# A change to a kernel

A Trainium2 kernel in Tile. Each change is traced through the code before it is run; then its result is given, and at the end why.

## The inputs

From the reference program:

~~~python
D_MODEL = 1024
BATCH = 1
SEQ = 256
DEPTH = 1
GRID_W = 64
CTX_LEN = 256
ATT_HEADS = 8
ATT_KV_HEADS = 2
ATT_GROUP = ATT_HEADS // ATT_KV_HEADS
ATT_HEAD_DIM = 64
ATT_WIDTH = ATT_HEADS * ATT_HEAD_DIM
ATT_KV_WIDTH = ATT_KV_HEADS * ATT_HEAD_DIM
WINDOW = 128
BLOCK = 128
ROPE_BASE = 10000.0
HG_WIDTH = D_MODEL // 2
HG_EXPAND = 128
HG_HEADS = HG_WIDTH // HG_EXPAND
CHUNK = 64
D_FF = 2816
N_MOD = 9
IN_WIDTH = ATT_WIDTH + 2 * ATT_KV_WIDTH + 5 * HG_WIDTH + 2 * D_MODEL
EPS = 1e-6
NEG_INF = -1e30
DEPTH_2 = 2
Q_BLOCK = 128
NEG_INF_2 = -1e30
LN_EPS = 1e-5
RMS_EPS = 1e-6
MLA_HEADS = 4
MLA_Q_RANK = 256
MLA_KV_RANK = 128
MLA_NOPE = 64
MLA_ROPE = 32
MLA_V = 64
ROPE_THETA = 10000.0
SB_HEADS = 4
SB_DIM = 64
SW_Q_HEADS = 8
SW_KV_HEADS = 2
SW_DIM = 64
SW_WINDOW = 128
DF_HEADS = 4
DF_DIM = 32
DF_VDIM = 2 * DF_DIM
A_WIDTH = MLA_HEADS * MLA_V
B_WIDTH = SB_HEADS * SB_DIM
C_WIDTH = SW_Q_HEADS * SW_DIM
D_WIDTH = DF_HEADS * DF_VDIM
N_BRANCH = 4
N_EXPERTS = 32
TOP_K = 2
def setup_inputs(seed=0):
    out = dict(first_inputs(seed))
    for name, value in second_inputs(seed + 1).items():
        if name != "x":
            out[name + "_2"] = value
    return out
def setup_inputs(seed=0):
    import zlib
    import numpy as np
    out = dict(_drawn_inputs(seed))
    spreads = {}
    factors = {'norm_pre': 3.391,
     'norm_post': 3.667,
     'attn_sink': 8.0,
     'hgrn_lb_fwd': 4.74,
     'hgrn_lb_bwd': 3.657,
     'hgrn_norm': 4.477,
     'mla_q_norm_2': 8.0,
     'mla_kv_norm_2': 8.0,
     'sw_sinks_2': 7.076,
     'df_lq1_2': 5.989,
     'df_lk1_2': 4.456,
     'df_lq2_2': 8.0,
     'df_lk2_2': 8.0,
     'df_subln_2': 8.0,
     'b_gate_2': 8.0,
     'ln1_b_2': 2.895,
     'ln2_b_2': 3.519}
    for name, (base, spread) in spreads.items():
        noise = np.random.default_rng([zlib.crc32(name.encode()), seed]).standard_normal(out[name].shape)
        drawn = base * np.exp(spread * noise) if base else spread * noise
        out[name] = __import__('jax').numpy.asarray(drawn.astype(out[name].dtype))
    for name, factor in factors.items():
        out[name] = (out[name] * factor).astype(out[name].dtype)
    return out
~~~

## The kernel

This version passes the check below. Parts that the changes do not touch are left out, as marked.

~~~python
import math
from collections import deque
from contextlib import ExitStack
import numpy as np
import concourse.bass as bass
import concourse.tile as tile
from concourse import mybir
FT = mybir.dt.float32
FR = mybir.dt.float32r
I32 = mybir.dt.int32
AF = mybir.ActivationFunctionType
OP = mybir.AluOpType
AX = mybir.AxisListType
PSUM = bass.MemoryType.PSUM
D = 1024
DT = 8
S = 256
FF = 2816
FT_N = 22
CAP = 32
# ... lines 21 to 27 stand in the diff
        self.nc = nc
        self.seq = []
        self.free = {"raw": deque(), "split": deque()}
        self.loaded = self.ready = self.taken = 0
        self.raw, self.parts, self.held, self.out = {}, {}, {}, []
        self.names = 0
        self.end = {}
    def add(self, ap, split=True, end=None):
        self.add_units([ap[i] for i in range(ap.shape[0])], split, end)
    def add_units(self, aps, split=True, end=None):
        self.seq += [(a, split) for a in aps]
        if end:
            self.end[end] = len(self.seq)
    def slots(self, kind, pool, n, until=None, **tag):
        for _ in range(n):
            self.free[kind].append((pool, f"{kind}{self.names}", self.end[until] if until else 1 << 30, tag))
            self.names += 1
# ... lines 45 to 51 left out
    def _give(self, i):
        kind, slot = self.held.pop(i)
        self.free[kind].append(slot)
    def _load(self):
        while self.loaded < len(self.seq):
            i = self.loaded
            slot = self._slot("raw", i)
# ... lines 59 to 62 left out
            self.raw[i] = t
            self.held[i] = ("raw", slot)
            self.loaded += 1
    def _prepare(self):
        nc = self.nc
        self._load()
        while self.ready < self.loaded:
            i = self.ready
            if self.seq[i][1]:
                slot = self._slot("split", i)
# ... lines 73 to 75 left out
                lo = slot[0].tile([128, 1024], FR, name=slot[1] + "l", **slot[3])
# ... lines 77 to 91 left out
    def more(self, out=None):
# ... lines 93 to 97 left out
def build(tc, A, out):
    nc = tc.nc
    es = ExitStack()
    V, SC, PE, GP = nc.vector, nc.scalar, nc.tensor, nc.gpsimd
    E = es.enter_context
    const = E(tc.tile_pool(name="const", bufs=1))
    psum = E(tc.tile_pool(name="psum", bufs=4, space=PSUM))
    st = Weights(nc)
    def pmm(tag="mm"):
        return psum.tile([128, 512], FT, name=tag, tag=tag, bufs=4)
# ... lines 108 to 111 left out
    def add(o, a, b):
        tt(o, a, b, OP.add)
    def copy_act(o, a):
        SC.activation(o, a, AF.Copy)
    def split(hi, lo, x):
        SC.activation(hi, x, AF.Copy)
        V.tensor_tensor(out=lo, in0=x, in1=hi, op=OP.subtract)
    def mm3(o, lh, ll, rh, rl, first, last):
        PE.matmul(o, lhsT=lh, rhs=rh, start=first, stop=False)
        PE.matmul(o, lhsT=lh, rhs=rl, start=False, stop=False)
        PE.matmul(o, lhsT=ll, rhs=rh, start=False, stop=last)
    def rsqrt(pool, v, n):
        t = pool.tile([128, n], I32, name="rs_t", bufs=2)
        y = pool.tile([128, n], FT, name="rs_y", bufs=4)
        w = pool.tile([128, n], FT, name="rs_w", bufs=2)
        V.tensor_scalar(t, v.bitcast(I32), 1, None, op0=OP.logical_shift_right)
        V.tensor_scalar(y.bitcast(I32), t, -1.0, float(0x5F3759DF), op0=OP.mult, op1=OP.add)
        for _ in range(3):
            V.scalar_tensor_tensor(w, y, -0.5, v, op0=OP.mult, op1=OP.mult)
            V.tensor_tensor(out=w, in0=w, in1=y, op=OP.mult)
            V.scalar_tensor_tensor(y, w, 1.5, y, op0=OP.add, op1=OP.mult)
        return y
# ... lines 134 to 136 left out
        V.tensor_scalar(t, v.bitcast(I32), 1, None, op0=OP.logical_shift_right)
# ... lines 138 to 145 left out
    GP.dma_start(out=cols, in_=A["cols"])
    ident = const.tile([128, 128], FT, name="ident")
    GP.dma_start(out=ident, in_=A["ident"])
    X = const.tile([128, 2, D], FT, name="X")
# ... lines 150 to 157 left out
    st.end["first"] = len(st.seq)
    own = Weights(nc)
    own.add(A["w_mod"][0:18], False)
# ... lines 161 to 165 left out
    for j in range(2, FT_N):
# ... lines 167 to 169 left out
        if j in (8, 19):
            st.end[f"in{j}"] = len(st.seq)
# ... lines 172 to 183 left out
    for d in range(DT):
# ... lines 185 to 188 left out
    st.add(A["w_out"], end="mixer")
    st.add(A["f2_in"])
    st.add(A["f2_out"], end="ffn2")
    for l in range(2):
        for n in ("ta", "fm_sw", "tb", "fm_df", "fm_sb", "fm_kr", "mla"):
            if n == "ta":
                st.add(A[n][l][0:2], "pool")
                st.add(A[n][l][2:])
            else:
                st.add(A[n][l])
# ... lines 199 to 208 stand in the diff
    st.slots("split", spl.enter_context(tc.tile_pool(name="splitp", bufs=1)), 2, "merge0")
    b1 = ExitStack()
    p1 = b1.enter_context(tc.tile_pool(name="p1", bufs=1))
    sel = p1.tile([128, 2], FT, name="sel")
    GP.dma_start(out=sel, in_=A["sel"])
    for i in range(2):
        SC.dma_start(out=X[:, i, :], in_=A["x"][i * 128:(i + 1) * 128, :])
    pc = ExitStack()
    pC = pc.enter_context(tc.tile_pool(name="pC", bufs=1, side="right"))
    C = pC.tile([128, 2, D], FT, name="C")
    for i in range(2):
        SC.dma_start(out=C[:, i, :], in_=A["ctx"][i * 128:(i + 1) * 128, :])
    tok = [X[:, 0, :], X[:, 1, :], C[:, 0, :], C[:, 1, :]]
    f = ExitStack()
    pf = f.enter_context(tc.tile_pool(name="pf", bufs=1))
    st.slots("raw", pf, 4, "first", tag="hid2", bufs=12)
    st.slots("split", pf, 4, "first", tag="hid2", bufs=12)
    st.more()
    OC, OCC, OB, OPRE, OPOST = 0, 8, 16, 88, 112
    scT = p1.tile([128, DT, 32], FT, name="scT")
# ... lines 229 to 233 left out
    def ada_step(n, half, tag="ax"):
        if half == 0:
            ada_P[n] = pmm(tag)
        P = ada_P[n]
        for u in (2 * half, 2 * half + 1):
# ... lines 239 to 244 left out
        st.more()
        if half == 0:
# ... lines 247 to 252 left out
        V.tensor_tensor(out=mod[:, 4 * n:4 * n + 4, :], in0=P2[:, 0:8].rearrange("p (a b) -> p a b", b=2),
                        in1=cols[:, OB + 4 * n:OB + 4 * n + 4, None].to_broadcast([128, 4, 2]), op=OP.add)
# ... lines 255 to 265 left out
    def bcast_rows(dst, c, scale=1.0):
# ... lines 267 to 272 left out
    def gate_rows(pool, i, r, w):
# ... lines 274 to 276 left out
        G = pool.tile([128, D], FT, name="G", bufs=1)
        bcast_rows(G, c, ROOT)
        return G
    def diagonal(pool, c):
        d = pool.tile([128, 128], FT, name="diag", bufs=3)
        SC.activation(d, ident, AF.Copy, scale=c)
        return d
# ... lines 284 to 290 left out
    def tile_T(x, emit, scale=None):
        for h in range(2):
            P = pmm("ax")
            P4 = P.rearrange("p (a b) -> p a b", a=4)
            for b in range(4):
                PE.matmul(P4[:, b, :], lhsT=x[:, 512 * h + 128 * b:512 * h + 128 * b + 128],
                          rhs=ident if scale is None else scale, start=True, stop=True)
            emit(4 * h, P4)
    def affine(o, p, g, b, act):
        if act:
            SC.activation(o, p, AF.Identity, bias=b, scale=g)
        else:
            V.tensor_scalar(o, p, g, b, op0=OP.mult, op1=OP.add)
    def affine_T(pool, x, i, dst, g, b, scale):
        sl = slice(128 * i, 128 * i + 128)
        def emit(d0, P):
            h = pool.tile([128, 4, 128], FT, name="h32t", bufs=2)
            for c in range(4):
                affine(h[:, c, :], P[:, c, :], g(d0 + c), b(d0 + c), d0 == 0)
            hi, lo = (dst[k][:, d0:d0 + 4, sl] for k in ("hi", "lo"))
# ... lines 311 to 316 left out
    def normed(pool, x, bufs=2):
        ss = pool.tile([128, 1], FT, name="ss", bufs=4)
        y = pool.tile([128, D], FT, name="xn", bufs=bufs)
        SC.activation(y, x, AF.Square, accum_out=ss)
        V.tensor_scalar(ss, ss, D * 1e-6, None, op0=OP.add)
        r = rsqrt1(pool, ss)
        V.tensor_scalar(y, x, r, None, op0=OP.mult)
# ... lines 324 to 335 left out
                GP.tensor_scalar(dst["hi"][:, d, :], h, 1.0, None, op0=OP.mult)
            else:
                V.tensor_copy(dst["hi"][:, d, :], h)
            V.tensor_tensor(out=dst["lo"][:, d, :], in0=h, in1=dst["hi"][:, d, :], op=OP.subtract)
        transposed_rows(ys, emit)
    class Post:
        def __init__(self, pool, x, G, y=None):
            self.pool, self.x, self.G = pool, x, G
            self.y = pool.tile([128, D], FT, name="py", bufs=2) if y is None else y
            self.sum_to = y is not None
            self.ss = pool.tile([128, 2], FT, name="pss", bufs=4)
        def half(self, h, P):
            sl = slice(512 * h, 512 * h + 512)
            y = self.y[:, sl]
            if self.sum_to:
                V.tensor_tensor(out=y, in0=P, in1=y, op=OP.add)
                P = y
            scr = self.pool.tile([128, 512], FT, name="pscr", bufs=1)
            SC.activation(scr, P, AF.Square, accum_out=self.ss[:, h:h + 1])
            (GP if self.sum_to else V).tensor_tensor(out=y, in0=P, in1=self.G[:, sl], op=OP.mult)
# ... lines 356 to 363 left out
    xT = [pf.tile([128, 2, 512], FT, name="xT", tag="Y", bufs=4) for _ in range(DT // 2)]
    ys = [normed(pf, t, 4) for t in tok]
    def rows_of(r):
        def keep(d, P):
            (copy_act if d % 2 else V.tensor_copy)(xT[d // 2][:, d % 2, 256 * r:256 * r + 256], P[:, :256])
# ... lines 369 to 381 left out
                GP.tensor_scalar(hT["hi"][:, d, :], xd, 1.0, None, op0=OP.mult)
            else:
                copy_act(hT["hi"][:, d, :], xd)
            V.tensor_tensor(out=hT["lo"][:, d, :], in0=xd, in1=hT["hi"][:, d, :], op=OP.subtract)
# ... lines 386 to 392 left out
        P = []
# ... lines 394 to 403 left out
        V.tensor_tensor(out=hd, in0=P[1][:, :n], in1=g, op=OP.mult)
# ... lines 405 to 418 left out
    P = [pmm() for _ in range(4)]
# ... lines 420 to 426 left out
    def swiglu_out(hs, ts, held=0, after=lambda u: None):
# ... lines 428 to 458 left out
    V.tensor_tensor(out=lbm, in0=lbz[:, :, 0, :], in1=lbz[:, :, 1, :], op=OP.max)
    V.tensor_tensor(out=lbe, in0=lbz, in1=lbm[:, :, None, :].to_broadcast([128, 2, 2, 4]), op=OP.subtract)
    SC.activation(lbe, lbe, AF.Exp)
    V.tensor_tensor(out=lbm, in0=lbe[:, :, 0, :], in1=lbe[:, :, 1, :], op=OP.add)
    V.reciprocal(lbm, lbm)
    V.tensor_tensor(out=lbc[:, :, 0, :], in0=lbe[:, :, 0, :], in1=lbm, op=OP.mult)
# ... lines 465 to 468 left out
        SC.dma_start(out=crow[r], in_=A["crows"][r:r + 1, :].to_broadcast([128, D]))
# ... lines 470 to 474 left out
    held = []
# ... lines 476 to 493 left out
    for j in range(2, FT_N):
        hs.append(swiglu_in(pf, hT, 512, 12))
        mod_tiles(mod_in(j))
        if j == 10:
            Y = [pf.tile([128, D], FT, name="y1", tag="Y", bufs=4) for _ in range(4)]
# ... lines 499 to 510 left out
    for r in range(2):
        ts = range(2 * r, 2 * r + 2)
        G = gate_rows(pf, 0, r, 0.5)
        posts = {t: Post(pf, tok[t], G, Y[t]) for t in ts}
        for h, t, P in swiglu_out(hs, ts, after=first_rows if r else (lambda u: mod_tiles(mod_last(u)))):
# ... lines 516 to 524 left out
    GP.dma_start(out=rows, in_=A["rows1"].to_broadcast([128, 520]))
# ... lines 526 to 530 left out
        return pt.tile(list(shape), dt, name="s2", tag="s2", bufs=7)
    t = s2()
    GP.dma_start(out=t[:, :384], in_=A["hsuf"])
    GP.tensor_scalar(Ms, t[:, :384].rearrange("p (a b) -> p a b", a=3), 1.0, None, op0=OP.mult)
    GP.tensor_scalar(ghn, ghn, 0.5, None, op0=OP.mult)
# ... lines 536 to 538 left out
        P = [pmm() for _ in ts]
# ... lines 540 to 573 left out
        V.tensor_tensor(out=qT[:, h, :], in0=p[:, :256], in1=s, op=OP.mult)
# ... lines 575 to 577 left out
    for i, P in enumerate(token_major(tiles4)):
# ... lines 579 to 584 left out
        P = pmm("ax")
# ... lines 586 to 593 left out
        V.tensor_tensor(out=kd, in0=K[i], in1=kd, op=OP.mult)
# ... lines 595 to 601 left out
        for i, P in enumerate(token_major(tiles4)):
# ... lines 603 to 623 left out
        P = pmm("ax")
# ... lines 625 to 639 left out
        P = pmm("ax")
# ... lines 641 to 652 left out
    GP.dma_start(out=rope, in_=A["rope1"])
    rperm = pt.tile([128, 128], FT, name="rperm")
    GP.dma_start(out=rperm, in_=A["rperm1"])
# ... lines 656 to 660 left out
        V.tensor_tensor(out=t, in0=P2[:, :256], in1=rope[:, 1, :], op=OP.mult)
        V.tensor_tensor(out=raw, in0=raw, in1=rope[:, 0, :], op=OP.mult)
        V.tensor_tensor(out=dst, in0=raw, in1=t, op=OP.add)
# ... lines 664 to 670 left out
    raw = s2()
# ... lines 672 to 680 left out
    pa = pc2.enter_context(tc.tile_pool(name="pa", bufs=1))
    amask = pa.tile([128, 2, 128], FT, name="amask")
    GP.dma_start(out=amask, in_=A["amask1"])
    Mh = pa.tile([128, 2, 2, 512], FR, name="Mh")
    for dr in range(2):
        for half in range(2):
# ... lines 687 to 690 left out
    GP.dma_start(out=hc_m, in_=A["hcmask"])
    ksum = pa.tile([128, 4, 256], FT, name="ksum")
    GP.tensor_tensor(out=ksum, in0=kT[:, 0], in1=kT[:, 1], op=OP.add)
# ... lines 694 to 696 left out
        P = pmm("ax")
        for k in range(4):
            PE.transpose(P[:, 128 * k:128 * k + 128], o[:, 128 * k:128 * k + 128], ident)
        sl = slice(128 * i, 128 * i + 128)
        split(dst["hi"][:, :, sl], dst["lo"][:, :, sl], P.rearrange("p (a b) -> p a b", a=4))
    def attention(i):
        nm = pa.tile([128, 8], FT, name="nmax", bufs=2)
        den = pa.tile([128, 8], FT, name="den", bufs=2)
        PO = pmm("ax")
        for j in range(4):
            for s in range(2):
# ... lines 708 to 719 left out
                PT = pmm("ax")
# ... lines 721 to 729 left out
        V.tensor_tensor(out=es_, in0=sink, in1=nm, op=OP.add)
        SC.activation(es_, es_, AF.Exp)
        V.tensor_tensor(out=den, in0=den, in1=es_, op=OP.add)
        V.reciprocal(den, den)
        o = pa.tile([128, 512], FT, name="oatt", tag="pr", bufs=3)
        V.tensor_tensor(out=o.rearrange("p (h d) -> p h d", h=8), in0=PO.rearrange("p (h d) -> p h d", h=8),
                        in1=den[:, :, None].to_broadcast([128, 8, 64]), op=OP.mult)
        rows_T(oaT, i, o)
        yield
    def within(i):
# ... lines 740 to 742 left out
        for half in range(2):
# ... lines 744 to 753 left out
            for l4 in range(4):
# ... lines 755 to 772 left out
                P4 = P.rearrange("p (h t) -> p h t", h=4)
# ... lines 774 to 795 left out
    for i, P in enumerate(token_major([(hx, 0), (hx, 1)])):
        g = pR.tile([128, 512], FT, name=f"hg{i}")
        SC.activation(g, P, AF.Tanh, scale=0.5)
        V.scalar_tensor_tensor(g, g, 1.0, P, op0=OP.add, op1=OP.mult)
        GP.tensor_tensor(out=g, in0=g, in1=ghn, op=OP.mult)
# ... lines 801 to 825 left out
    GP.dma_start(out=mk, in_=A["masks2"][:, 0:2, :])
    before = pk.tile([128, 128], FT, name="before")
    GP.dma_start(out=before, in_=A["masks2"][:, 3, 256:384])
    posi = pk.tile([128, 256], I32, name="posi")
    GP.dma_start(out=posi, in_=A["positions"].to_broadcast([128, 256]))
    posqi = pk.tile([128, 2], I32, name="posqi")
    GP.dma_start(out=posqi, in_=A["positions"].rearrange("o (a p) -> p (o a)", p=128))
    g_ = ExitStack()
    pg = g_.enter_context(tc.tile_pool(name="pg", bufs=1))
    st.slots("split", pg, 2, "mixer")
    G = gate_rows(pg, 1, 0, 1.0)
    ohT, mT = ({k: pg.tile([128, n, 256], FR, name=m + k) for k in ("hi", "lo")} for m, n in (("ohT", 4), ("mT", DT)))
    for i in range(2):
        o = OP_[i]
        ss = pg.tile([128, 1], FT, name="hss", bufs=2)
        scr = pg.tile([128, 512], FT, name="pscr", bufs=1)
        SC.activation(scr, o, AF.Square, accum_out=ss)
        V.tensor_scalar(ss, ss, 1.0 / 512, 1e-6, op0=OP.mult, op1=OP.add)
        V.scalar_tensor_tensor(o, o, rsqrt1(pg, ss), HG[i], op0=OP.mult, op1=OP.mult)
# ... lines 845 to 847 left out
        GP.tensor_tensor(out=a, in0=a, in1=gd, op=OP.add)
        SC.activation(mT["hi"][:, 2 * e:2 * e + 2, :], a, AF.Copy, scale=0.5)
        V.scalar_tensor_tensor(mT["lo"][:, 2 * e:2 * e + 2, :], a, 0.5, mT["hi"][:, 2 * e:2 * e + 2, :], op0=OP.mult, op1=OP.subtract)
# ... lines 851 to 854 left out
    for i, P in enumerate(token_major([(mT, 0), (mT, 1)])):
        posts[i].half(0, P)
    for i, P in enumerate(token_tiles([(mT, 0), (mT, 1)])):
# ... lines 858 to 862 left out
    c2 = E(tc.tile_pool(name="c2", bufs=1, side="right"))
    m2 = c2.tile([128, 768], FT, name="m2")
    for o, a, b, n in ((0, 0, 0, 128), (128, 2, 0, 384), (512, 3, 0, 256)):
        GP.dma_start(out=m2[:, o:o + n], in_=A["masks2"][:, a, b:b + n])
    causal, maskB, tri, ones = m2[:, 0:128], m2[:, 128:512], m2[:, 512:640], m2[:, 640:768]
    cnt = c2.tile([128, 2, 128], FR, name="cnt")
    hbg = c2.tile([128, 64], FT, name="hbg")
    V.tensor_scalar(hbg, cols[:, 208:272], 0.5, None, op0=OP.mult)
    iota = c2.tile([128, 64], FT, name="iota")
    GP.dma_start(out=iota, in_=A["iota"].to_broadcast([128, 64]))
    lower = c2.tile([128, 80], FT, name="lower")
    GP.dma_start(out=lower, in_=A["lower"].to_broadcast([128, 80]))
    wr = c2.tile([128, DT, 32], FT, name="wr")
    GP.dma_start(out=wr, in_=A["w_router"])
    rb = c2.tile([128, 32], FT, name="rb")
    GP.dma_start(out=rb, in_=A["router_bias"].to_broadcast([128, 32]))
    dist = c2.tile([128, 2, 384], FT, name="dist")
    cs = c2.tile([128, 2, 256], FT, name="cs")
    def tables():
# ... lines 882 to 888 left out
        V.tensor_scalar(dd[:, 0:128], pos[:, 0:128], posq[:, 0:1], -1.0, op0=OP.subtract, op1=OP.mult)
        V.tensor_scalar(dd[:, 128:384], pos, posq[:, 1:2], -1.0, op0=OP.subtract, op1=OP.mult)
        V.tensor_tensor(out=dist[:, 0, :], in0=dd, in1=mk[:, 0, :], op=OP.add)
# ... lines 892 to 898 left out
        c_2 = float(np.float32(np.floor((two_pi - c_1) * 2 ** 21) / 2 ** 21))
        c_3 = two_pi - c_1 - c_2
        for i in range(2):
# ... lines 902 to 905 left out
            V.tensor_scalar(kq, kq, magic, None, op0=OP.subtract)
            V.scalar_tensor_tensor(rr, kq, -c_1, ang, op0=OP.mult, op1=OP.add)
            V.scalar_tensor_tensor(rr, kq, -c_2, rr, op0=OP.mult, op1=OP.add)
            V.scalar_tensor_tensor(rr, kq, -c_3, rr, op0=OP.mult, op1=OP.add)
            if i == 0:
                V.tensor_scalar(rr, rr, math.pi / 2, None, op0=OP.add)
            V.tensor_scalar(rr, rr, 3.1415925, -3.1415925, op0=OP.min, op1=OP.max)
# ... lines 913 to 920 stand in the diff
    class Stats:
        def __init__(self, pool, name):
            self.pool = pool
            self.sums, self.sq = (pool.tile([128, 2], FT, name=n + name) for n in ("sum", "sq"))
            self.c, self.d, self.v, self.nm = (pool.tile([128, 1], FT, name=n + name) for n in ("sc", "sd", "sv", "sm"))
        def half(self, h, x, scr):
            if h == 0:
                V.tensor_scalar(self.c, self.sums[:, 0:1], -1.0 / 512, None, op0=OP.mult)
            SC.activation(scr, x, AF.Square, bias=self.c, accum_out=self.sq[:, h:h + 1])
            if h == 0:
                V.tensor_scalar(self.sq[:, 0:1], self.sq[:, 0:1], D * 1e-5, None, op0=OP.add)
        def mean(self):
            s = self.sums
            V.tensor_scalar(self.nm, s[:, 0:1], s[:, 1:2], -1.0 / D, op0=OP.add, op1=OP.mult)
        def deviation(self):
            s, d, v = self.sums, self.d, self.v
            V.tensor_scalar(d, s[:, 1:2], s[:, 0:1], 1.0 / 32, op0=OP.subtract, op1=OP.mult)
            V.tensor_scalar(v, d, d, self.sq[:, 0:1], op0=OP.mult, op1=OP.subtract)
            V.tensor_scalar(v, v, self.sq[:, 1:2], -1.0 / D, op0=OP.subtract, op1=OP.mult)
            self.r = rsqrt1(self.pool, v)
    f = ExitStack()
    pf = f.enter_context(tc.tile_pool(name="pf2", bufs=1))
    st.slots("split", pf, 2, "ffn2")
    hs = []
    for j in range(FT_N):
        hs.append(swiglu_in(pf, hx, 256, FT_N))
        if j == 4:
            G = gate_rows(pf, 2, 0, 0.5)
            tables()
    posts = [Post(pf, tok[i], G) for i in range(2)]
    xT = x_parts("x")
    for h, i, P in swiglu_out(hs, range(2), 4):
        posts[i].half(h, P)
        if h:
            posts[i].finish()
            sl = slice(128 * i, 128 * i + 128)
            tile_T(X[:, i, :], lambda d, P: split(xT["hi"][:, d:d + 4, sl], xT["lo"][:, d:d + 4, sl], P))
# ... lines 958 to 960 left out
    U = E(tc.tile_pool(name="shared", bufs=1, side="right"))
    def unit(shape, name, dt=FT):
        return U.tile([128] + list(shape), dt, name=name, tag="u", bufs=SHARED)
    DN_ALPHA = 4.0 ** 0.25
    sw_slopes = [2.0 ** (-8.0 * (i + 1) / 8) for i in range(8)]
    df_slopes = [2.0 ** (-8.0 * (i + 1) / 4) for i in range(4)]
    for l in range(2):
        L = ExitStack()
# ... lines 969 to 978 stand in the diff
        OT = [pL.tile([128, 1280], FT, name=f"o{i}") for i in range(2)]
        at = ExitStack()
        pa = at.enter_context(tc.tile_pool(name="pa2", bufs=1))
        st.slots("split", pa, 1, f"att{l}")
        def rowin(name, shape, src):
            t = pa.tile([128] + list(shape), FT, name=name)
            GP.dma_start(out=t, in_=src)
            return t
        rw = rowin("rw", [200], A["rows2"][l:l + 1, :].to_broadcast([128, 200]))
# ... lines 988 to 993 left out
        V.tensor_reduce(lam, lsc.rearrange("p (a c) -> p a c", a=2), axis=AX.X, op=OP.add)
        SC.activation(lam, lam, AF.Exp)
        nlam = pa.tile([128, 1], FT, name="nlam")
        V.tensor_tensor(out=nlam, in0=lam[:, 1:2], in1=lam[:, 0:1], op=OP.subtract)
        V.tensor_scalar(nlam, nlam, -lam_init, None, op0=OP.add)
        V.tensor_scalar(subln, subln, 1.0 - lam_init, None, op0=OP.mult)
        cT = {k: pa.tile([128, 3, 256], FR, name="cT" + k) for k in ("hi", "lo")}
# ... lines 1001 to 1003 left out
        for i, P in enumerate(token_major(xt2)):
            scr = pa.tile([128, 256], FT, name="scr2", bufs=2)
            SC.activation(scr, P[:, 0:256], AF.Square, accum_out=css[:, i, 0:1])
            SC.activation(scr[:, :128], P[:, 256:384], AF.Square, accum_out=css[:, i, 1:2])
            t = pa.tile([128, 384], FT, name="cn", bufs=2)
            V.tensor_copy(t, P[:, :384])
            copy_act(swv[:, i, :], P[:, 384:512])
            cn.append(t)
        V.tensor_scalar(css[:, :, 0], css[:, :, 0], 1.0 / 256, 1e-6, op0=OP.mult, op1=OP.add)
        V.tensor_scalar(css[:, :, 1], css[:, :, 1], 1.0 / 128, 1e-6, op0=OP.mult, op1=OP.add)
        r = rsqrt(pa, css.rearrange("p a b -> p (a b)"), 4)
# ... lines 1015 to 1017 left out
        for k in range(3):
            P = pmm("ax")
            for i in range(2):
                PE.transpose(P[:, 128 * i:128 * i + 128], cn[i][:, 128 * k:128 * k + 128], ident)
            h = pa.tile([128, 256], FT, name="scr2", bufs=2)
# ... lines 1023 to 1027 left out
        def transposed(prs):
            PT = pmm("ax")
# ... lines 1030 to 1096 left out
        for i in range(2):
# ... lines 1098 to 1130 left out
            sq = pa.tile([128, 256], FT, name="scr2", bufs=2)
# ... lines 1132 to 1242 left out
        mo = moe_es.enter_context(tc.tile_pool(name="mo", bufs=1, side="right"))
        gb = mo.tile([128, 2, D], FT, name="gb")
        gr, br = gb[:, 0, :], gb[:, 1, :]
        at = ExitStack()
        pg = at.enter_context(tc.tile_pool(name="pg2", bufs=1))
        def small(shape, name, pool=pg):
            return pool.tile([128] + list(shape), FT, name=name)
# ... lines 1250 to 1258 left out
        g1, b1_ = lncol(l, 0), lncol(l, 1)
        g2, b2 = lncol(l, 2), lncol(l, 3)
# ... lines 1261 to 1276 left out
        for d in range(DT):
# ... lines 1278 to 1297 left out
            SC.activation(mT["hi"][:, d, :], m, AF.Copy, scale=0.5)
            V.scalar_tensor_tensor(mT["lo"][:, d, :], m, 0.5, mT["hi"][:, d, :], op0=OP.mult, op1=OP.subtract)
        st.more()
        st.slots("split", U, 2, f"merge{l}", tag="u", bufs=SHARED)
        st.slots("raw", U, SHARED - 4, f"moe{l}", tag="u", bufs=SHARED)
        st.more()
        score = small([2, 32], "score", mo)
        selx = mo.tile([128, 2, 32], FR, name="selx")
        rows_, lg = [Stats(pg, str(i)) for i in range(2)], {}
        def add_up(i, h, P):
            x = X[:, i, 512 * h:512 * h + 512]
            V.scalar_tensor_tensor(x, x, DN_ALPHA, P, op0=OP.mult, op1=OP.add, accum_out=rows_[i].sums[:, h:h + 1])
            scr = pg.tile([128, 512], FT, name="lscr", bufs=1)
            rows_[i].half(h, x, scr)
            P = pmm("ax")
            for b in range(4):
                PE.transpose(P[:, 128 * b:128 * b + 128], x[:, 128 * b:128 * b + 128], ident)
            xr = pg.tile([128, 4, 128], FT, name="xr", bufs=2)
            copy_act(xr, P.rearrange("p (a b) -> p a b", a=4))
            if h == 0:
                lg[i] = pmm("ax")
            for b in range(4):
                d = 4 * h + b
                PE.matmul(lg[i][:, 0:32], lhsT=xr[:, b, :], rhs=wrg[:, d, :], start=d == 0, stop=d == DT - 1)
        def ranks(v, n, name):
            m = v.shape[1]
            gt = small([m, n, n], name + "t")
            other, own = v[:, :, None, :].to_broadcast([128, m, n, n]), v[:, :, :, None].to_broadcast([128, m, n, n])
            V.tensor_tensor(out=gt, in0=other, in1=own, op=OP.subtract)
            o = 0 if n == 4 else 16
            tri_ = lower[:, o:o + n * n].rearrange("p (a b) -> p a b", a=n)
            V.tensor_tensor(out=gt, in0=gt, in1=tri_[:, None, :, :].to_broadcast([128, m, n, n]), op=OP.is_gt)
            rk = small([m, n], name + "r")
            V.tensor_reduce(rk, gt, axis=AX.X, op=OP.add)
            return rk
        zs = small([2, 32], "z")
        def logits(i):
            rows_[i].mean()
            V.scalar_tensor_tensor(zs[:, i, :], wrs[:, 0, :], rows_[i].nm, lg[i][:, 0:32], op0=OP.mult, op1=OP.add)
            rows_[i].deviation()
            nr, r = small([1], f"nr{i}"), rows_[i].r
# ... lines 1339 to 1347 stand in the diff
            gsc = small([2, 8], "gsc")
            V.tensor_tensor(out=bias_.rearrange("p (i g) e -> p i (g e)", i=2), in0=score,
                            in1=rb[:, None, :].to_broadcast([128, 2, 32]), op=OP.add)
            rk = ranks(bias_, 4, "rk")
            V.scalar_tensor_tensor(top2, rk, 1.5, bias_, op0=OP.is_lt, op1=OP.mult)
            V.tensor_reduce(gsc.rearrange("p i g -> p (i g)"), top2, axis=AX.X, op=OP.add)
            V.tensor_scalar(rk, rk, 1.5, None, op0=OP.is_lt)
            gk = ranks(gsc, 8, "gk").rearrange("p i g -> p (i g)")
            V.scalar_tensor_tensor(selx.rearrange("p i (g e) -> p (i g) e", e=4), gk[:, :, None].to_broadcast([128, 16, 4]), 0.5,
# ... lines 1357 to 1368 stand in the diff
        for i, P in enumerate(token_tiles([(mT, 0), (mT, 1)])):
# ... lines 1370 to 1377 stand in the diff
        place = small([2, 32], "place", mo)
        V.scalar_tensor_tensor(place, PP[:, 0:64].rearrange("p (a b) -> p a b", a=2), 1.0, selx, op0=OP.add, op1=OP.mult)
        PP = pmm("ax")
        for i in range(2):
            PE.matmul(PP[:, 0:32], lhsT=cnt[:, 0, :], rhs=selx[:, i, :], start=i == 0, stop=i == 1)
        most = small([32], "most", mo)
        copy_act(most, PP[:, 0:32])
        for i in range(2):
            normed_rows(i, *nr_[i])
        at.close()
        L.close()
# ... lines 1389 to 1394 stand in the diff
        pe = r4.enter_context(tc.tile_pool(name="pe", bufs=1))
        gm, gs = small([2, 32], "gm", mo), small([2, 2], "gs", mo)
        def weights():
            V.tensor_tensor(out=gm, in0=selx, in1=score, op=OP.mult)
# ... lines 1399 to 1451 stand in the diff
            def hidden(p):
                P = quads[p]["P"]
                hs_ = pe.tile([128, 256], FT, name="ehs", bufs=2)
                SC.activation(hs_, P[:, 0:256], AF.Silu)
                V.tensor_tensor(out=hs_, in0=P[:, 256:512], in1=hs_, op=OP.mult)
                quads[p]["hs"] = hs_
            def hidden_T(p):
                PT = pmm("ax")
                for k in range(2):
                    PE.transpose(PT[:, 128 * k:128 * k + 128], quads[p]["hs"][:, 128 * k:128 * k + 128], ident)
                hT_ = pe.tile([128, 2, 128], FT, name="ehT", bufs=2)
                copy_act(hT_, PT[:, :256].rearrange("p (a b) -> p a b", a=2))
                quads[p]["hT"] = hT_
            def second(p):
                d_ = quads[p]
                d_["y"] = []
                for h in range(2):
                    P = pmm("ax")
                    ws = [w2_of(p, s, h) for s in range(4)]
                    for k in range(2):
                        for s in range(4):
                            PE.matmul(P[32 * s:32 * s + 32, :], lhsT=d_["hT"][:, k, 32 * s:32 * s + 32],
                                      rhs=ws[s](k), start=k == 0, stop=k == 1, tile_position=(0, 32 * s))
                    after()
                    yh, yl = (pe.tile([128, 512], FR, name=n, bufs=2) for n in ("yh", "yl"))
                    SC.activation(yh, P, AF.Copy, scale=d_["gsl"])
                    V.scalar_tensor_tensor(yl, P, d_["gsl"], yh, op0=OP.mult, op1=OP.subtract)
                    d_["y"].append((yh, yl))
            def combine(p):
# ... lines 1481 to 1518 stand in the diff
            return lambda k: t[:, 512 * k:512 * k + 512]
# ... lines 1520 to 1574 stand in the diff
    k, m = w.shape
    return np.ascontiguousarray(w.reshape(k // 128, 128, m // 128, 128).transpose(2, 1, 0, 3)).reshape(m // 128, 128, k)
def mov(w, n=512):
    k, m = w.shape
    w = w.reshape(k // 128, 128, m // n, n).transpose(2, 0, 1, 3).reshape(-1, 2, 128, n)
    return np.ascontiguousarray(w.transpose(0, 2, 1, 3)).reshape(-1, 128, 2 * n)
def col(v):
    return np.ascontiguousarray(np.asarray(v, np.float32).reshape(-1, 128).T)
def layout(I):
    o = {}
    o["x"] = I["x"].reshape(S, D)
    o["ctx"] = I["ctx"].reshape(S, D)
    o["ident"] = np.eye(128, dtype=np.float32)
# ... lines 1588 to 1593 left out
    o["w_mod"] = np.ascontiguousarray(I["w_ada"][0][:, 2048:].T).reshape(56, 128, D)
    o["crows"] = np.concatenate([I["c"].reshape(1, D), I["c_ctx"].reshape(1, D)])
# ... lines 1596 to 1602 left out
    at = np.cumsum([0, 512, 128, 128, 512, 512, 512, 512, 512, 1024, 1024])
    p = {n: w[:, at[i]:at[i + 1]] for i, n in enumerate(("aq", "ak", "av", "hq", "hff", "hfb", "hi", "hg", "ga", "gh"))}
    p["aq"] = p["aq"].reshape(D, 2, 4, 64).transpose(0, 2, 1, 3).reshape(D, 512)
# ... lines 1606 to 1628 left out
    half = 16
# ... lines 1630 to 1669 left out
    at = np.cumsum([0, 256, 128, 32, 256, 256, 256, 512, 128, 128, 256, 256, 256])
    ta, tb, fm, mla, br, gate, moe = [], [], {}, [], [], [], []
# ... lines 1672 to 1714 left out
~~~

## The check

Each version is built for the chip and then run in the instruction-level simulator with its race detector on. The run must end, and the outputs must be finite and agree with the reference within bounds. A version can fail by a data race, a semaphore race, a deadlock, NaN or inf, wrong values, a read of memory that it has not written, or a refusal by the build. The simulator fills memory that was never written with NaN and refuses most reads of bytes that still belong to an earlier tile. Tile gives a tile its slot at its first write; tiles of one tag take their slots in the order in which the code first writes them, while other ready work may be reordered; a deadlock over slots is found when the kernel is built.

## Change 1, to the kernel above

~~~diff
--- before.py
+++ after.py
@@ -21,7 +21,7 @@
 ETB = 2
 QUADS = 8
 RING3 = 10
-RING4 = 3
+RING4 = 4
 SHARED = 13
 class Weights:
     def __init__(self, nc):
@@ -199,10 +199,7 @@
         st.add(A["w_gate"][l], end=f"att{l}")
         st.add(A["w_br"][l])
         st.add(A["w_out2"][l], end=f"merge{l}")
-        order = list(range(16))
-        for p in range(QUADS):
-            order += [24 * (p + 1) + u for u in range(16) if p < QUADS - 1] + [24 * p + 16 + u for u in range(8)]
-        st.add_units([A["moe"][l, u] for u in order], False, end=f"moe{l}")
+        st.add(A["moe"][l], False, end=f"moe{l}")
     ringp = E(tc.tile_pool(name="ringp", bufs=1))
     st.slots("raw", ringp, 6)
     spl = ExitStack()
@@ -913,8 +910,16 @@
             SC.activation(cs[:, i, :], rr, AF.Sin)
         V.tensor_scalar(cs[:, 1, :], cs[:, 1, :], cols[:, OFRQ + 1:OFRQ + 2], None, op0=OP.mult)
     cosT, sinT = cs[:, 0, :], cs[:, 1, :]
+    class Halves:
+        def __init__(self, name):
+            self.t = [c2.tile([128, 4, 256], FR, name=f"{name}{h}", tag="xp", bufs=4) for h in range(2)]
+        def __getitem__(self, at):
+            p, d, t = at
+            if isinstance(d, int):
+                return self.t[d // 4][p, d % 4, t]
+            return self.t[d.start // 4][p, d.start % 4:(d.stop - 1) % 4 + 1, t]
     def x_parts(n):
-        return {k: c2.tile([128, DT, 256], FR, name=n + k, tag="x" + k) for k in ("hi", "lo")}
+        return {k: Halves(n + k) for k in ("hi", "lo")}
     def lncol(l, w):
         o = 138 + 32 * l + 8 * w
         return cols[:, o:o + 8]
@@ -969,10 +974,8 @@
         pL = L.enter_context(tc.tile_pool(name="pL", bufs=1))
         if l:
             xT = x_parts("x")
-            def keep(i):
-                sl = slice(128 * i, 128 * i + 128)
-                tile_T(X[:, i, :], lambda d, P: split(xT["hi"][:, d:d + 4, sl], xT["lo"][:, d:d + 4, sl], P))
-            second_norm(lambda i, h: None if h == 0 else keep(i))
+            with tc.tile_pool(name="pn", bufs=1) as pn:
+                norm_T(pn, xT)
             st.more()
             moe_es.close()
         xt2 = [(xT, 0), (xT, 1)]
@@ -1339,9 +1342,9 @@
             V.scalar_tensor_tensor(zs[:, i, :], zs[:, i, :], r, wrs[:, 1, :], op0=OP.mult, op1=OP.add)
             V.tensor_tensor(out=nr, in0=rows_[i].nm, in1=r, op=OP.mult)
             return nr, r
-        split_rows = []
+        sigmoid = []
         def route():
-            split_rows.append(SC.activation(zs, zs, AF.Exp, scale=-1.0))
+            sigmoid.append(SC.activation(zs, zs, AF.Exp, scale=-1.0))
             V.tensor_scalar(zs, zs, 1.0, None, op0=OP.add)
             V.reciprocal(score, zs)
             bias_, top2 = small([16, 4], "biased"), small([16, 4], "top2")
@@ -1357,12 +1360,9 @@
                                    rk, op0=OP.is_lt, op1=OP.mult)
         def normed_rows(i, nr, r):
             for h in range(2):
-                sl = slice(512 * h, 512 * h + 512)
-                x = X[:, i, sl]
-                with tc.issue_after(split_rows[0].ins) if i or h else ExitStack():
+                x = X[:, i, 512 * h:512 * h + 512]
+                with tc.issue_after(sigmoid[0].ins):
                     SC.activation(x, x, AF.Identity, bias=nr, scale=r)
-                    copy_act(xh[:, i, sl], x)
-                split_rows.append(GP.tensor_tensor(out=xl[:, i, sl], in0=x, in1=xh[:, i, sl], op=OP.subtract))
         for i, P in enumerate(token_major([(mT, 0), (mT, 1)])):
             add_up(i, 0, P)
         nr_ = []
@@ -1370,8 +1370,6 @@
             add_up(i, 1, P)
             nr_.append(logits(i))
         route()
-        xs = x_parts("s")
-        xh, xl = (xs[k].rearrange("p (i a) b -> p i (a b)", i=2) for k in ("hi", "lo"))
         PP = pmm("ax")
         PE.matmul(PP[:, 0:64], lhsT=cnt[:, 1, :], rhs=selx.rearrange("p i e -> p (i e)"), start=True, stop=False)
         PE.matmul(PP[:, 32:64], lhsT=cnt[:, 0, :], rhs=selx[:, 0, :], start=False, stop=True)
@@ -1389,6 +1387,7 @@
         spl.close()
         r4 = ExitStack()
         st.slots("raw", U, 4, f"moe{l}", tag="u", bufs=SHARED)
+        st.slots("raw", c2, 4, f"moe{l}", tag="xp", bufs=4)
         if RING4:
             st.slots("raw", r4.enter_context(tc.tile_pool(name="ring4", bufs=1)), RING4, f"moe{l}")
         st.more()
@@ -1399,53 +1398,48 @@
             V.tensor_reduce(gs[:, 0, :], gm, axis=AX.X, op=OP.add)
             V.reciprocal(gs[:, 1, :], gs[:, 0, :])
             V.tensor_tensor(out=gm, in0=gm, in1=gs[:, 1, :, None].to_broadcast([128, 2, 32]), op=OP.mult)
-        def expert_pass(place, w13_of, w2_of, after, acc):
-            groups, quads = {}, {}
-            def group(q):
-                OH = pe.tile([128, 2, 8, CAP], FR, name="OH", bufs=2)
+        def expert_pass(place, w13_of, w2_of, after, main):
+            quads = {}
+            def gather(p):
+                OH = pe.tile([128, 2, 4, CAP], FT, name="OH", bufs=2)
                 for i in range(2):
-                    V.tensor_tensor(out=OH[:, i], in0=iota[:, None, :CAP].to_broadcast([128, 8, CAP]),
-                                    in1=place[:, i, 8 * q:8 * q + 8, None].to_broadcast([128, 8, CAP]), op=OP.is_equal)
-                groups[q] = OH.rearrange("p i e s -> p i (e s)"), {}
-            def gather(q, h):
-                OH, xg = groups[q]
-                xg[h] = pe.tile([128, 4, 256], FT, name="xg", bufs=3)
-                for b in range(0, 4, 2):
+                    V.tensor_tensor(out=OH[:, i], in0=iota[:, None, :CAP].to_broadcast([128, 4, CAP]),
+                                    in1=place[:, i, 4 * p:4 * p + 4, None].to_broadcast([128, 4, CAP]), op=OP.is_equal)
+                OH = OH.rearrange("p i e s -> p i (e s)")
+                xg = pe.tile([128, DT, 128], FT, name="xg", bufs=2)
+                for h in range(2):
                     P = pmm("ax")
-                    for c in range(2):
-                        d = 4 * h + b + c
-                        n = 0
+                    for b in range(4):
+                        d = 4 * h + b
                         for i in range(2):
-                            for part in (xh, xl):
-                                PE.matmul(P[:, 256 * c:256 * c + 256], lhsT=part[:, i, 128 * d:128 * d + 128], rhs=OH[:, i, :],
-                                          start=n == 0, stop=n == 3)
-                                n += 1
-                    for c in range(2):
-                        d = 4 * h + b + c
-                        affine(xg[h][:, b + c, :], P[:, 256 * c:256 * c + 256], g1[:, d:d + 1], b1_[:, d:d + 1], b)
+                            PE.matmul(P[:, 128 * b:128 * b + 128], lhsT=X[:, i, 128 * d:128 * d + 128], rhs=OH[:, i, :],
+                                      start=i == 0, stop=i == 1)
+                    for b in range(4):
+                        d = 4 * h + b
+                        affine(xg[:, d, :], P[:, 128 * b:128 * b + 128], g1[:, d:d + 1], b1_[:, d:d + 1], h)
+                return OH, xg
             def prepare(p):
-                OH = groups[p // 2][0][:, :, 128 * (p % 2):128 * (p % 2) + 128]
+                OH, xg = gather(p)
                 PT = pmm("ax")
                 for i in range(2):
-                    PE.transpose(PT[:, 128 * i:128 * i + 128], OH[:, i, :].bitcast(FT), ident)
+                    PE.transpose(PT[:, 128 * i:128 * i + 128], OH[:, i, :], ident)
                 for i in range(2):
-                    PE.matmul(PT[:, 256:260], lhsT=OH[:, i, :].bitcast(FT), rhs=gm[:, i, 4 * p:4 * p + 4],
+                    PE.matmul(PT[:, 256:260], lhsT=OH[:, i, :], rhs=gm[:, i, 4 * p:4 * p + 4],
                               start=i == 0, stop=i == 1)
                 ohT = pe.tile([128, 256], FR, name="ohT", bufs=3)
                 copy_act(ohT, PT[:, :256])
                 gsl = pe.tile([128, 1], FT, name="gsl", bufs=3)
                 for s in range(4):
                     V.tensor_copy(gsl[32 * s:32 * s + 32, :], PT[32 * s:32 * s + 32, 256 + s:257 + s])
-                quads[p] = {"ohT": ohT, "gsl": gsl, "P": pmm("ax")}
+                quads[p] = {"xg": xg, "ohT": ohT, "gsl": gsl, "P": pmm("ax")}
             def first(p, us):
-                P, xg = quads[p]["P"], groups[p // 2][1]
-                o = 128 * (p % 2)
+                P, xg = quads[p]["P"], quads[p]["xg"]
                 for u in us:
                     ws = [w13_of(p, s, u) for s in range(4)]
                     for kk in range(2):
                         k = 2 * u + kk
                         for s in range(4):
-                            PE.matmul(P[32 * s:32 * s + 32, :], lhsT=xg[k // 4][:, k % 4, o + 32 * s:o + 32 * s + 32],
+                            PE.matmul(P[32 * s:32 * s + 32, :], lhsT=xg[:, k, 32 * s:32 * s + 32],
                                       rhs=ws[s](kk), start=k == 0, stop=k == DT - 1,
                                       tile_position=(0, 32 * s))
                     after()
@@ -1481,38 +1475,25 @@
                 d_ = quads.pop(p)
                 for h in range(2):
                     for i in range(2):
-                        o = acc[2 * i + h] if acc else pmm("ax")
                         for n, y in enumerate(d_["y"][h]):
-                            PE.matmul(o, lhsT=d_["ohT"][:, 128 * i:128 * i + 128], rhs=y,
-                                      start=n == 0 and (p == 0 or not acc), stop=n == 1 and (p == QUADS - 1 or not acc))
-                        if not acc:
-                            x = X[:, i, 512 * h:512 * h + 512]
-                            V.scalar_tensor_tensor(x, o, 1.0 / DN_ALPHA, x, op0=OP.mult, op1=OP.add)
-            group(0)
-            if acc:
+                            PE.matmul(acc[2 * i + h], lhsT=d_["ohT"][:, 128 * i:128 * i + 128], rhs=y,
+                                      start=main and n == 0 and p == 0, stop=main and n == 1 and p == QUADS - 1)
+            if main:
                 weights()
-            for h in range(2):
-                gather(0, h)
             prepare(0)
-            first(0, range(4))
             for p in range(QUADS):
-                q = p // 2 + 1
+                first(p, range(4))
+                if p:
+                    combine(p - 1)
                 hidden(p)
-                if q < QUADS // 2:
-                    if p % 2 == 0:
-                        group(q)
-                    gather(q, p % 2)
+                if main and p == QUADS - 3:
+                    more_rounds()
                 if p < QUADS - 1:
                     prepare(p + 1)
-                    first(p + 1, (0, 1))
-                if p:
-                    combine(p - 1)
                 hidden_T(p)
-                if p < QUADS - 1:
-                    first(p + 1, (2, 3))
                 second(p)
-                if acc and p in (1, QUADS - 2):
-                    residual(int(p > 1))
+                if main and p >= QUADS - 3:
+                    residual(p - QUADS + 3)
             combine(QUADS - 1)
         def taken(*_):
             t = st.take()
@@ -1520,55 +1501,88 @@
         acc = [pmm() for _ in range(4)]
         cm = small([9], "cm", mo)
         rounds = mo.tile([128, 1], I32, name="rounds")
+        V.tensor_reduce(cm[:, 7:8], most, axis=AX.X, op=OP.max)
+        V.tensor_scalar(cm[:, 0:7], iota[:, 0:7], float(CAP), cm[:, 7:8], op0=OP.mult, op1=OP.is_lt)
+        V.tensor_reduce(cm[:, 8:9], cm[:, 0:7], axis=AX.X, op=OP.add)
+        V.tensor_copy(rounds, cm[:, 8:9])
+        rest = small([2, 32], "rest", mo)
+        V.tensor_copy(rest, place)
         def residual(step):
             if step == 0:
-                V.tensor_reduce(cm[:, 7:8], most, axis=AX.X, op=OP.max)
-                V.tensor_scalar(cm[:, 0:7], iota[:, 0:7], float(CAP), cm[:, 7:8], op0=OP.mult, op1=OP.is_lt)
-                V.tensor_reduce(cm[:, 8:9], cm[:, 0:7], axis=AX.X, op=OP.add)
-                V.tensor_copy(rounds, cm[:, 8:9])
-                with tc.issue_after(split_rows[-1].ins):
-                    for i in range(2):
-                        for c, op in ((gr, OP.mult), (br, OP.add)):
-                            GP.tensor_tensor(out=X[:, i, :], in0=X[:, i, :], in1=c, op=op)
-            else:
+                for i in range(2):
+                    for c, op in ((gr, OP.mult), (br, OP.add)):
+                        V.tensor_tensor(out=X[:, i, :], in0=X[:, i, :], in1=c, op=op)
+            elif step == 1:
                 rows_of_norm(2)
-        expert_pass(place, taken, taken, st.more, acc)
-        nr = nc.values_load(rounds[0:1, 0:1], min_val=0, max_val=S // CAP - 1)
-        with tc.For_i(0, nr, 1):
-            def own(i):
-                def part(k):
-                    t = pe.tile([128, 512], FT, name="ow", bufs=1)
-                    nc.sync.dma_start(out=t, in_=A["moe"][l, i, :, 512 * k:512 * k + 512])
-                    return t
-                return part
-            V.tensor_scalar(place, place, -float(CAP), None, op0=OP.add)
-            expert_pass(place, lambda p, s, u: own(24 * p + 4 * u + s), lambda p, s, h: own(24 * p + 16 + 4 * h + s), lambda: None, None)
-        stats2 = [Stats(mo, f"b{i}") for i in range(2)]
-        scr2 = pe.tile([128, 512], FT, name="ow", bufs=1)
-        for i in range(2):
+        def more_rounds():
+            nr = nc.values_load(rounds[0:1, 0:1], min_val=0, max_val=S // CAP - 1)
+            with tc.For_i(0, nr, 1):
+                def own(i):
+                    def part(k):
+                        t = pe.tile([128, 512], FT, name="ow", bufs=1)
+                        nc.sync.dma_start(out=t, in_=A["moe"][l, i, :, 512 * k:512 * k + 512])
+                        return t
+                    return part
+                V.tensor_scalar(rest, rest, -float(CAP), None, op0=OP.add)
+                expert_pass(rest, lambda p, s, u: own(24 * p + 4 * u + s), lambda p, s, h: own(24 * p + 16 + 4 * h + s),
+                            lambda: None, False)
+        expert_pass(place, taken, taken, st.more, True)
+        sums, sq = small([2, 2], "sumb", mo), small([2, 2], "sqb", mo)
+        half_c, nm, dv, var = (small([2], n, mo) for n in ("scb", "smb", "sdb", "svb"))
+        for h in range(2):
+            for i in range(2):
+                x = X[:, i, 512 * h:512 * h + 512]
+                V.scalar_tensor_tensor(x, x, DN_ALPHA, acc[2 * i + h], op0=OP.mult, op1=OP.add, accum_out=sums[:, i, h:h + 1])
+                if h == 0:
+                    V.tensor_scalar(half_c[:, i:i + 1], sums[:, i, 0:1], -1.0 / 512, None, op0=OP.mult)
+                scr = pe.tile([128, 512], FT, name="ow", bufs=1)
+                SC.activation(scr, x, AF.Square, bias=half_c[:, i:i + 1], accum_out=sq[:, i, h:h + 1])
+        V.tensor_tensor(out=nm, in0=sums[:, :, 0], in1=sums[:, :, 1], op=OP.add)
+        V.tensor_scalar(nm, nm, -1.0 / D, None, op0=OP.mult)
+        V.tensor_tensor(out=dv, in0=sums[:, :, 1], in1=sums[:, :, 0], op=OP.subtract)
+        V.scalar_tensor_tensor(dv, dv, 1.0 / D, dv, op0=OP.mult, op1=OP.mult)
+        V.scalar_tensor_tensor(var, sq[:, :, 0], D * 1e-5, sq[:, :, 1], op0=OP.add, op1=OP.add)
+        V.tensor_tensor(out=var, in0=var, in1=dv, op=OP.subtract)
+        V.tensor_scalar(var, var, 1.0 / D, None, op0=OP.mult)
+        def norm_T(pool, xT):
+            for i in range(2):
+                SC.activation(X[:, i, :], X[:, i, :], AF.Identity, bias=nm[:, i:i + 1])
+            r = rsqrt(pool, var, 2)
+            diag = [diagonal(pool, r[:, i:i + 1]) for i in range(2)]
             for h in range(2):
-                x = X[:, i, 512 * h:512 * h + 512]
-                V.scalar_tensor_tensor(x, x, DN_ALPHA, acc[2 * i + h], op0=OP.mult, op1=OP.add, accum_out=stats2[i].sums[:, h:h + 1])
-                stats2[i].half(h, x, scr2)
-        def second_norm(then):
+                for i in range(2):
+                    sl = slice(128 * i, 128 * i + 128)
+                    P = pmm("ax")
+                    P4 = P.rearrange("p (a b) -> p a b", a=4)
+                    for b in range(4):
+                        d = 4 * h + b
+                        PE.matmul(P4[:, b, :], lhsT=X[:, i, 128 * d:128 * d + 128], rhs=diag[i], start=True, stop=True)
+                    t = pool.tile([128, 4, 128], FT, name="h32t", bufs=2)
+                    for b in range(4):
+                        affine(t[:, b, :], P4[:, b, :], g2[:, 4 * h + b:4 * h + b + 1], b2[:, 4 * h + b:4 * h + b + 1], i == 0)
+                    hi, lo = (xT[k][:, 4 * h:4 * h + 4, sl] for k in ("hi", "lo"))
+                    (V.tensor_copy if i else copy_act)(hi, t)
+                    V.tensor_tensor(out=lo, in0=t, in1=hi, op=OP.subtract)
             for i in range(2):
-                stats2[i].mean()
+                V.scalar_tensor_tensor(X[:, i, :], X[:, i, :], r[:, i:i + 1], gr, op0=OP.mult, op1=OP.mult)
+                GP.tensor_tensor(out=X[:, i, :], in0=X[:, i, :], in1=br, op=OP.add)
+        def norm_rows():
+            for i in range(2):
                 for h in range(2):
                     x, sl = X[:, i, 512 * h:512 * h + 512], slice(512 * h, 512 * h + 512)
-                    SC.activation(x, x, AF.Identity, bias=stats2[i].nm)
-                    GP.tensor_tensor(out=x, in0=x, in1=gr[:, sl], op=OP.mult)
-                stats2[i].deviation()
+                    V.scalar_tensor_tensor(x, x, nm[:, i:i + 1], gr[:, sl], op0=OP.add, op1=OP.mult)
+            r = rsqrt(mo, var, 2)
+            for i in range(2):
                 for h in range(2):
                     x, sl = X[:, i, 512 * h:512 * h + 512], slice(512 * h, 512 * h + 512)
-                    V.scalar_tensor_tensor(x, x, stats2[i].r, br[:, sl], op0=OP.mult, op1=OP.add)
-                    then(i, h)
+                    V.scalar_tensor_tensor(x, x, r[:, i:i + 1], br[:, sl], op0=OP.mult, op1=OP.add)
+                    (nc.sync if h else nc.scalar).dma_start(out=out[128 * i:128 * i + 128, sl], in_=x)
         r4.close()
         spl = ExitStack()
         if l == 0:
             st.slots("split", spl.enter_context(tc.tile_pool(name="splitp", bufs=1)), 2, "merge1")
         else:
-            second_norm(lambda i, h: nc.sync.dma_start(out=out[128 * i:128 * i + 128, 512 * h:512 * h + 512],
-                                                       in_=X[:, i, 512 * h:512 * h + 512]))
+            norm_rows()
             moe_es.close()
     es.close()
 def stat(w):
~~~

### Trace

**Step 1. Inventory, in the diff's order.**
- `RING4` goes from 3 to 4: one more 4 KiB raw slot in `ring4`.
- The MoE weights are queued in natural order instead of the interleaved `order`.
- `Halves`: four [128, 4, 256] tiles of tag `xp` in `c2` replace tags `xhi` and `xlo`.
- At `l == 1`, `norm_T(pn, xT)` replaces `second_norm` with `keep`.
- `split_rows` becomes `sigmoid`, and `normed_rows` no longer writes `xh`, `xl`. The `xs` tiles are gone.
- Four `xp` slots are lent to the weight stream.
- `expert_pass`: `gather(p)` reads `X` in FT per quad. OH and xg shapes change, and the loop order changes.
- `combine` always adds into `acc`. `more_rounds` is called inside the main pass.
- `residual` now runs on V, at `p >= QUADS - 3`.
- The tail has new statistics, `norm_T` and `norm_rows`.

**Step 2. Does the weight order match the takes?** The queue is now 24p + 0..23. Trip p=0 runs `first(p, range(4))`: u=0..3, s=0..3, sixteen takes, then `second(0)` takes eight, h=0,1 by s. Trip p=1 starts at unit 24. Trip p=7 ends at 24·7+23 = 191. The `own` indices `24 * p + 4 * u + s` and `24 * p + 16 + 4 * h + s` give the same layout. `taken` is the only consumer in the main pass, because the extra rounds use `own`. The orders agree.

**Step 3. Are `Halves` indices right?** For `d:d + 4` with d=0: tile 0, 0:(3%4)+1 = 0:4. With d=4: tile 1, 0:(7%4)+1 = 0:4. An integer d=5 gives tile 1, column 1. One set is hi0, hi1, lo0, lo1, four tiles on four slots of 4 KiB. The old pair was 2 × 8 KiB, so the space is the same. A raw slot of 1024 words is also 4 KiB. The loans end at `moe{l}`, so the l=1 set is written after those weights are consumed, and the first set is read before the loans. No cycle appears.

**Step 4. Space.** `ring4` grows 4 KiB. In `pe`, OH goes from 2 × 2 KiB to 2 × 1 KiB, and xg from 3 × 4 to 2 × 4 KiB, a fall of 6 KiB. `mo` swaps small tiles for small tiles. `pn` holds two 2 KiB `h32t`, three 512-byte diagonals and small scalars, and closes before `pa2`. The growth is small.

**Step 5. Do the nested rounds run out of slots?** `more_rounds()` runs at p=5, after `combine(4)` and `hidden(5)`. The outer tiles still needed are ohT(5), gsl(5) and ehs(5).
- ohT has three slots. The inner pass holds p and p+1 at `prepare(p + 1)`, so with the outer one that is three.
- gsl has the same count.
- ehs has two slots: the outer one plus one inner.
- yh and yl have two slots each. The outer pair was freed by `combine(4)`, and inner `combine(p - 1)` comes before `second(p)`.
- P(5) in tag `ax` was read by `hidden(5)` and is free.

The counts fit.

**Step 6. Are the `acc` accumulation flags right?** `start=main and n == 0 and p == 0` fires once per bank, in outer `combine(0)` at trip p=1. Inner combines, with start and stop False, happen at trip 5, after the bits are set, and so they add. Stop fires in outer `combine(7)`. Each `acc` tile is its own bank, and the tag `mm` has four buffers. `gm` was written by `weights()` before `prepare(0)`. The sum is sound.

**Step 7. Is `gather` legal?** The operands are both FT in SBUF, [128,128] by [128,128], and the output is 128 columns of a bank. Each b finishes its two matmuls before the next `start`. That clears only bits in the bank, as the Trainium skill's PSUM page says, and finished data stays. P is 512 words, one bank.

**Step 8. What does `X` hold at each gather?** Previously the gather read `xh`/`xl`, separate copies, so `residual(0)` at p=1 could rewrite `X` freely. Now it reads `lhsT=X[:, i, 128 * d:128 * d + 128]`. The normalized rows z are in `X` after `normed_rows`, and `affine(..., g1, b1_)` makes g1·z+b1. The question is whether all eight gathers precede the rewrite `X = X*gr + br`.
- Before the loop: `prepare(0)`, z.
- Trip 0: `prepare(1)`, z.
- Trip 4: `prepare(5)`, z.
- Trip 5: `more_rounds()` reads z and `prepare(6)` reads z. Then come `hidden_T(5)` and `second(5)`, then `if main and p >= QUADS - 3: residual(p - QUADS + 3)`, which is `residual(0)`. That runs `V.tensor_tensor(out=X[:, i, :], in0=X[:, i, :], in1=c, op=op)` with gr and br.
- Trip 6: `first(6)`, `combine(5)`, `hidden(6)`, then `if p < QUADS - 1: prepare(p + 1)`, which is `prepare(7)`. Its gather reads the rewritten `X`.

Tile keeps the read after the write. It is therefore no race, but the value is wrong for quad 7, experts 28 to 31: the input becomes g1·(g1·z+b1)+b1.

**Step 9. Could the second affine be harmless?** Only with g1 one and b1 zero. The inputs multiply `ln1_b_2` by 2.895, so b1 is not left at zero. The drawn values of the gain are not printed. Tokens routed to four of 32 experts, in two layers, get a shifted expert input, and the error enters the second norm and the output.

**Step 10. The rest of the residual.** `residual(1)` at p=6 loads the second norm's rows into gr and br after the rewrite has read them. `residual(2)` does nothing. These are in order.

**Step 11. Tail statistics.** With c = s0/512, D·var = Σ(x−c)² − (s1−s0)²/D. `dv` is (dv/D)·dv, the eps term D·1e-5 is added once, and the result is divided by D. `nm` is −(s0+s1)/D. `norm_T` centres `X`, multiplies by a diagonal of r, then scales rows by r and gr and adds br. `g2`, `b2` still hold l=0's columns when it is called at l=1. `norm_rows` does (x+nm)·gr, then ·r + br. All agree.

**Step 12. `rest` and `rounds`.** `rest` is copied from `place` before the pass and lowered by CAP per round. `most` is written before its pool siblings read it, and `rounds` is written before `values_load`. Nothing is unwritten.

**Step 13. Weighing.** The slots, flags and order hold. One certain fault remains: `residual(0)` at trip 5 precedes the quad 7 gather at trip 6 on every schedule. The forecast is finite outputs that disagree with the reference. The only doubt is whether the gains and biases are large enough to exceed the bound.

Verdict before the run: it gives wrong values (chance of passing: 5 in 100).

### Result

The version deadlocked.

~~~text
DeadlockException: Deadlock detected!
Tile ohT_12543 (needed by I-12495, BassTileLoopBlock from kernel.py::1519) is waiting for a slot of tag 'ohT' (without tag= or offset=, a tile's tag is its name) of pool 'pe' (bufs=3); only 1 of that tag's slots is held (by ohT_12351), but this control-flow block can't start until as many are free as its body uses.
Tile raw44_14269 (needed by I-14270, InstDMACopy from kernel.py::62) is waiting for a slot of tag 'u' of pool 'shared' (bufs=13); all of that tag's slots are held by raw35_12416, raw36_12418, raw37_12420, raw38_12430, raw39_12432, raw40_12434, raw41_12436, raw42_12446, raw43_12448, raw44_12255, raw45_12265, raw46_12267, raw47_12269.
Tile raw48_14290 (needed by I-14291, InstDMACopy from kernel.py::62) is waiting for a slot of tag 'xp' of pool 'c2' (bufs=4); all of that tag's slots are held by raw48_12271, raw49_12281, raw50_12283, raw51_12285.
Tile raw52_14314 (needed by I-14315, InstDMACopy from kernel.py::62) is waiting for a slot of tag 'raw52' (without tag= or offset=, a tile's tag is its name) of pool 'ring4' (bufs=1); all of that tag's slots are held by raw52_12287.
Tile raw53_14316 (needed by I-14317, InstDMACopy from kernel.py::62) is waiting for a slot of tag 'raw53' (without tag= or offset=, a tile's tag is its name) of pool 'ring4' (bufs=1); all of that tag's slots are held by raw53_12297.
Tile raw54_14318 (needed by I-14319, InstDMACopy from kernel.py::62) is waiting for a slot of tag 'raw54' (without tag= or offset=, a tile's tag is its name) of pool 'ring4' (bufs=1); all of that tag's slots are held by raw54_12299.
Tile raw55_14320 (needed by I-14321, InstDMACopy from kernel.py::62) is waiting for a slot of tag 'raw55' (without tag= or offset=, a tile's tag is its name) of pool 'ring4' (bufs=1); all of that tag's slots are held by raw55_12301.
[cut]
~~~

## Trying a fix

The first line says that the loop block needs as many free `ohT` slots in `pe` as its body uses; `bufs=3`, one held. The body repeats eight `prepare` calls, so it uses all three. `more_rounds()` at `p == QUADS - 3` runs while outer `ohT`(5) awaits `combine(5)`. `gsl`(5) and `ehs`(5) are held likewise. The later `raw` lines concern queued loads, held up behind it; the message is cut. The added `more_rounds()` call sets it off. The rounds need tags of their own for these three. Every trip holds an `ohT` there, and rounds before `combine(0)` would lose their sums to its `start`. Two `ohT` and `gsl` and one `ehs` suffice per pass. Step 8's fault also needs cure: `residual(0)` must follow `prepare(7)`.

~~~diff
--- before.py
+++ after.py
@@ -1401,4 +1401,5 @@
         def expert_pass(place, w13_of, w2_of, after, main):
             quads = {}
+            own_tag = "" if main else "_r"
             def gather(p):
                 OH = pe.tile([128, 2, 4, CAP], FT, name="OH", bufs=2)
@@ -1427,7 +1428,7 @@
                     PE.matmul(PT[:, 256:260], lhsT=OH[:, i, :], rhs=gm[:, i, 4 * p:4 * p + 4],
                               start=i == 0, stop=i == 1)
-                ohT = pe.tile([128, 256], FR, name="ohT", bufs=3)
+                ohT = pe.tile([128, 256], FR, name="ohT" + own_tag, bufs=2)
                 copy_act(ohT, PT[:, :256])
-                gsl = pe.tile([128, 1], FT, name="gsl", bufs=3)
+                gsl = pe.tile([128, 1], FT, name="gsl" + own_tag, bufs=2)
                 for s in range(4):
                     V.tensor_copy(gsl[32 * s:32 * s + 32, :], PT[32 * s:32 * s + 32, 256 + s:257 + s])
@@ -1446,5 +1447,5 @@
             def hidden(p):
                 P = quads[p]["P"]
-                hs_ = pe.tile([128, 256], FT, name="ehs", bufs=2)
+                hs_ = pe.tile([128, 256], FT, name="ehs" + own_tag, bufs=1)
                 SC.activation(hs_, P[:, 0:256], AF.Silu)
                 V.tensor_tensor(out=hs_, in0=P[:, 256:512], in1=hs_, op=OP.mult)
@@ -1493,6 +1494,6 @@
                 hidden_T(p)
                 second(p)
-                if main and p >= QUADS - 3:
-                    residual(p - QUADS + 3)
+                if main and p >= QUADS - 2:
+                    residual(p - QUADS + 2)
             combine(QUADS - 1)
         def taken(*_):
~~~

`OH`, `xg`, `ehT`, `yh`, `yl` and `ax`, which the loop body also uses, are free after `hidden(5)`. `combine(p - 1)` precedes `prepare(p + 1)`, so two `ohT` suffice. The tiles grow about 1 KiB, below the 2 KiB net that `pe` and `ring4` gave back. All gathers read `X` before `residual(0)` at trip 6. The risks are another held slot, sums in `acc` across the loop, and left-out `rows_of_norm`. Chance of passing: 77 in 100.

The patched version passed the check.

The run bears out that separate tags and the later `residual(0)` together pass; neither hunk was tested alone, and the patched version was not run on a chip. The patch cures the slot shortage and keeps the rounds inside the main pass. "The rounds need tags of their own" is too strong: by the printed code, finishing and combining the live quad before the call would also free the slots. The patch gives up one outer `ohT`, `gsl` and `ehs` buffer.

## Why change 1 failed

The earlier kernel ran its loop after the final `combine(QUADS - 1)`, with every quad popped, so no quad's tiles lay across it. The order fault of `X` rests on another rule: Tile keeps program order between a write and a later read, so a misplaced rewrite gives wrong values without a race.

On a chip. The build stops while the instructions are being ordered, so no program exists and nothing reaches a chip.

The trace in hindsight. Step 5 went wrong: "ohT has three slots. The inner pass holds p and p+1 at `prepare(p + 1)`, so with the outer one that is three." It assumed that the loop's tiles take slots one at a time beside the outer tile. The same error passed `gsl`, and `ehs` with "the outer one plus one inner". The step had rightly listed `ohT(5)`, `gsl(5)` and `ehs(5)` as still needed; comparing the slots left free beside them with all that the body uses would have shown the shortage. The slots part of step 13's "The slots, flags and order hold" falls with it. Its forecast of finite outputs was not reached.

Step 8's order fault stands in the code. The build stopped first, so its effect was not run. The patched version lacks it: `p >= QUADS - 2` puts `residual(0)` in trip 6 after `prepare(7)`.

To carry over. When a runtime loop or another control-flow block shares pool tags with the code around it, list for each such tag every tile written before the block, not used in it and still read after it, and require that the slots left beside them cover all that the body uses. Counting inner and outer tiles as if they took slots in turn is not enough.
